# A change to a kernel

A Trainium2 kernel in Tile. Each change is traced through the code before it is run; then its result is given, and at the end why.

## The inputs

From the reference program:

~~~python
D_MODEL = 1024
BATCH = 1
SEQ = 1024
DEPTH = 1
DEC_BATCH = 1
DEC_SEQ = 1024
PAST_LEN = 128
N_MEM = 256
DA_HEADS = 4
DA_DH = D_MODEL // 16
DA_DV = 2 * DA_DH
DA_W = DA_HEADS * DA_DV
CV_W = D_MODEL // 4
CONV_K = 3
MX_HEADS = 4
MX_DH = D_MODEL // 16
MX_W = MX_HEADS * MX_DH
MIX_W = DA_W + CV_W + MX_W
QK_W = 2 * DA_HEADS * DA_DH
SPLITS = (QK_W, QK_W, DA_W, DA_W, CV_W, CV_W, CV_W, CV_W, MX_W, MX_W)
IN_W = sum(SPLITS)
ROPE_THETA = 500000.0
ROT_DIM = DA_DH // 4
Q_BLOCK = 128
ALPHA = (2 * DEPTH) ** 0.25
BETA = (8 * DEPTH) ** -0.25
LN_EPS = 1e-5
kernel_name = "hybrid_diffattn_shortconv_memxattn_encoder"
_first_inputs = setup_inputs
_narrow_inputs = setup_inputs
~~~

The reference program's inputs, by name, type and shape:

~~~text
x_prompt: float32 [1, 1024, 1024]
x_sample: float32 [1, 1024, 1024]
mem_prompt: float32 [1, 256, 1024]
mem_sample: float32 [1, 256, 1024]
in_ln_g: float32 [1024]
in_ln_b: float32 [1024]
w_in: float32 [1, 1024, 3584]
w_mem_kv: float32 [1, 1024, 512]
lam_q1: float32 [1, 64]
lam_k1: float32 [1, 64]
lam_q2: float32 [1, 64]
lam_k2: float32 [1, 64]
subln_g: float32 [1, 128]
conv_w: float32 [1, 3, 256]
w_o: float32 [1, 1024, 1024]
ln_g: float32 [1, 1024]
ln_b: float32 [1, 1024]
~~~

## The kernel

This version passes the check below.

~~~python
import heapq
import math
from contextlib import ExitStack
import numpy as np
import concourse.bass as bass
import concourse.tile as tile
from concourse import mybir
from concourse.masks import make_identity
from concourse._compat import with_exitstack
F32 = mybir.dt.float32
F32R = mybir.dt.float32r
AF = mybir.ActivationFunctionType
ALU = mybir.AluOpType
AX = mybir.AxisListType
PSUM = bass.MemoryType.PSUM
DRAM = bass.MemoryType.DRAM
P = 128
D = 1024
S = 1024
HS = 512
KB = D // P
H = 4
DH = 64
NMEM = 256
ROT = 16
THETA = 500000.0
ALPHA = 2.0 ** 0.25
EPS = 1e-5
LAM_INIT = 0.8 - 0.6 * math.exp(0.0)
QSCALE = DH ** -0.5
Q0, K0, V0, G0 = 0, 512, 1024, 1536
CB, CC, CH, CG = 2048, 2304, 2560, 2816
QM, GM = 3072, 3328
MKV = 3584
SETS = (("A", 1), ("B", 1), ("N", 6), ("V", 4), ("G", 4), ("CB", 2), ("CC", 2), ("CH", 2), ("CG", 2),
        ("QM", 2), ("GM", 2), ("MK", 2), ("MV", 2))
TILE = {}
for _n, _c in SETS:
    for _j in range(_c):
        TILE[_n, _j] = len(TILE)
NT = len(TILE)
def column_order():
    hc = np.arange(8)[:, None] * DH
    tiles = []
    for off in (0, ROT // 2):
        x = (hc + off + np.arange(ROT // 2)[None, :]).reshape(-1)
        tiles.append(np.concatenate([Q0 + x, K0 + x]))
    rest = (hc + ROT + np.arange(DH - ROT)[None, :]).reshape(-1)
    tiles.extend(np.concatenate([Q0 + rest, K0 + rest]).reshape(6, P))
    for base, n in ((V0, 4), (G0, 4), (CB, 2), (CC, 2), (CH, 2), (CG, 2), (QM, 2), (GM, 2), (MKV, 4)):
        for j in range(n):
            tiles.append(base + j * P + np.arange(P))
    return np.concatenate(tiles)
def rope_tables():
    inv = (np.float32(THETA) ** (-np.arange(0, ROT, 2, dtype=np.float32) / np.float32(ROT))).astype(np.float32)
    ang = np.arange(S, dtype=np.float32)[:, None] * inv[None, :]
    out = np.zeros((2, P, 2, HS), np.float32)
    for i, f in enumerate((np.cos, np.sin)):
        t = f(ang).astype(np.float32).T
        full = np.tile(t, (16, 1))
        full[:64] *= np.float32(QSCALE)
        out[0, :, i] = full[:, :HS]
        out[1, :, i] = full[:, HS:]
    return out
class Flow:
    def __init__(self):
        self.t, self.n, self.due = 0.0, 0, []
    def pe(self, ns):
        self.t += ns
        while self.due and self.due[0][0] <= self.t:
            heapq.heappop(self.due)[2]()
    def after(self, ns, fn):
        done = []
        def once():
            if not done:
                done.append(True)
                fn()
        self.n += 1
        heapq.heappush(self.due, (self.t + ns, self.n, once))
        return once
    def flush(self):
        while self.due:
            self.t = max(self.t, self.due[0][0])
            heapq.heappop(self.due)[2]()
@with_exitstack
def encoder(ctx, tc, x0, x1, xt1, memt, wt, wo, cols, lam4, rope, ln_rows, y0, y1):
    nc = tc.nc
    X, Y = (x0, x1), (y0, y1)
    fl = Flow()
    after = fl.after
    ctx.enter_context(tc.manual_schedule())
    pool = ctx.enter_context(tc.tile_pool(name="sb", bufs=1))
    dram = ctx.enter_context(tc.tile_pool(name="dr", bufs=1, space=DRAM))
    psS = ctx.enter_context(tc.tile_pool(name="psS", bufs=2, space=PSUM))
    psF = ctx.enter_context(tc.tile_pool(name="psF", bufs=1, space=PSUM))
    psT = ctx.enter_context(tc.tile_pool(name="psT", bufs=1, space=PSUM))
    psO = ctx.enter_context(tc.tile_pool(name="psO", bufs=1, space=PSUM))
    BUFS = dict(wraw=2, wh=2, wl=2, raw=2, kst=3, qraw=2, qd=3, vh=2, vl=2, e0=8, e1=2, th=2, tl=2,
                ev=4, gt=2, og=2, sq=1, rb=1, xt=2, cu=1, cy=1, small=16)
    def sb(shape, dt, tag, name):
        return pool.tile(shape, dt, tag=tag, name=name, bufs=BUFS.get(tag, 1))
    dma = nc.sync.dma_start
    V, G, A, T = nc.vector, nc.gpsimd, nc.scalar, nc.tensor
    def hi_of(out, x, scale=1.0):
        G.tensor_scalar(out, x, scale, 1.0, op0=ALU.mult, op1=ALU.mult)
    def lo_of(out, x, hi, eng=None):
        (eng or V).tensor_tensor(out, x, hi.bitcast(F32), op=ALU.subtract)
    def flat(t, offset, ap):
        return bass.AP(tensor=t.tensor, offset=t.offset + offset, ap=ap)
    const = {}
    def constants():
        ident = const["ident"] = pool.tile([P, P], F32, name="ident")
        make_identity(nc, ident)
        ones = const["ones"] = pool.tile([P, 1], F32, name="ones")
        G.memset(ones, 1.0)
        mhalf = const["mhalf"] = pool.tile([P, 8], F32, name="mhalf")
        G.memset(mhalf, -0.5)
        ccol = const["ccol"] = pool.tile([P, 32], F32, name="ccol")
        dma(ccol, cols)
        lamt = const["lamt"] = sb([P, 4, DH], F32, "rb", "lamt")
        dma(lamt, flat(lam4, 0, [[0, P], [DH, 4], [1, DH]]))
    def small_constants():
        ccol, lamt = const["ccol"], const["lamt"]
        gain = const["gain"] = pool.tile([P, 1], F32, name="gain")
        V.tensor_scalar(gain, ccol[:, 22:23], 0.5 * (1.0 - LAM_INIT), None, op0=ALU.mult)
        cwh = const["cwh"] = pool.tile([P, 2, 3], F32, name="cwh")
        V.tensor_scalar(cwh, ccol[:, 16:22].rearrange("p (j k) -> p j k", j=2), 0.5, None, op0=ALU.mult)
        lpr = sb([P, 2, DH], F32, "sq", "lpr")
        V.tensor_tensor(lpr[:, 0], lamt[:, 0], lamt[:, 1], op=ALU.mult)
        V.tensor_tensor(lpr[:, 1], lamt[:, 2], lamt[:, 3], op=ALU.mult)
        ls = pool.tile([P, 2], F32, name="ls")
        V.reduce_sum(ls, lpr, axis=AX.X)
        le = pool.tile([P, 2], F32, name="le")
        A.activation(le, ls, AF.Exp)
        lam = const["lam"] = pool.tile([P, 1], F32, name="lam")
        V.tensor_scalar(lam, le[:, 0:1], le[:, 1:2], LAM_INIT, op0=ALU.subtract, op1=ALU.add)
    def dt_(shape, name):
        return dram.tile(shape, F32, name=name)
    qk_d = [dt_([16, DH, S], f"qk{g}") for g in range(2)]
    g_d = [dt_([H, P, S], f"gate{g}") for g in range(2)]
    qm_d = [dt_([2, P, S], f"qm{g}") for g in range(2)]
    gm_d = [dt_([2, P, S], f"gm{g}") for g in range(2)]
    km_d = dt_([2, P, 2 * NMEM], "km")
    vm_d = dt_([4, P, NMEM], "vm")
    mix_d = [[dt_([KB, P, HS], f"mix{g}_{i}") for i in range(2)] for g in range(2)]
    st_d = dt_([2, S], "st")
    stats = [pool.tile([P, 8, 2], F32, name=f"st{g}") for g in range(2)]
    hT = {}
    def new_hT(half):
        for k in range(KB):
            for n in "hl":
                hT[n, k, half] = sb([P, HS], F32R, f"{n}{k}_{half}", f"hT{n}{k}_{half}")
    def row_stats(g, t, xt):
        st = stats[g]
        bs = sb([P, 2, 6], F32, "small", "bs")
        for j in range(2):
            V.bn_stats(bs[:, j, :], xt[:, j * HS:(j + 1) * HS])
        mv = sb([P, 2], F32, "small", "mv")
        V.bn_aggr(mv, bs)
        ve = sb([P, 1], F32, "small", "ve")
        G.tensor_scalar(ve, mv[:, 1:2], 1.0, EPS, op0=ALU.mult, op1=ALU.add)
        G.tensor_tensor(st[:, t, 1:2], ve, const["mhalf"][:, 0:1], op=ALU.pow)
        G.tensor_scalar(st[:, t, 0:1], mv[:, 0:1], -1.0, 1.0, op0=ALU.mult, op1=ALU.mult)
    xs = []
    def load_x(t):
        xs.append(sb([P, D], F32, ("kst", "kst", "kst", "qd", "qd", "qd", "e1", "e1")[t], "x"))
        dma(xs[t], X[0][t * P:(t + 1) * P, :])
    def norm_tile(t):
        row_stats(0, t, xs[t])
        st = stats[0]
        V.tensor_scalar(xs[t], xs[t], st[:, t, 0:1], st[:, t, 1:2], op0=ALU.add, op1=ALU.mult)
    def norm_transpose(half, kb):
        gcol, bcol = const["ccol"][:, 0:8], const["ccol"][:, 8:16]
        pt = psT.tile([P, HS], F32, tag="t", name="pt")
        for i in range(4):
            T.transpose(pt[:, i * P:(i + 1) * P], xs[4 * half + i][:, kb * P:(kb + 1) * P], const["ident"])
        hf = sb([P, HS], F32, "ev", "hf")
        A.activation(hf, pt, AF.Identity, bias=bcol[:, kb:kb + 1], scale=gcol[:, kb:kb + 1])
        hi_of(hT["h", kb, half], hf)
        lo_of(hT["l", kb, half], hf, hT["h", kb, half])
        fl.pe(440)
    def stats_step(t):
        x = sb([P, D], F32, "raw", "xs")
        dma(x, X[1][t * P:(t + 1) * P, :])
        def run():
            row_stats(1, t, x)
            if t == 7:
                for i in range(2):
                    after(2000, lambda i=i: dma(flat(st_d, i * S, [[1, P], [P, 8]]), stats[1][:, :, i]))
        after(5000, run)
    def second_norm(half, gap):
        gcol, bcol = const["ccol"][:, 0:8], const["ccol"][:, 8:16]
        rows = sb([P, 2, HS], F32, "cu" if half else "cy", "strow")
        dma(rows, flat(st_d, half * HS, [[0, P], [S, 2], [1, HS]]))
        new_hT(half)
        c = slice(half * HS, half * HS + HS)
        def step(kb):
            x = sb([P, HS], F32, "xt", "xt")
            dma(x, xt1[kb * P:(kb + 1) * P, c])
            hi, lo = hT["h", kb, half], hT["l", kb, half]
            after(2300, lambda: V.tensor_tensor(x, x, rows[:, 0], op=ALU.add))
            after(3000, lambda: G.tensor_tensor(x, x, rows[:, 1], op=ALU.mult))
            after(4100, lambda: A.activation(x, x, AF.Identity, bias=bcol[:, kb:kb + 1], scale=gcol[:, kb:kb + 1]))
            after(4800, lambda: hi_of(hi, x))
            after(5400, lambda: lo_of(lo, x, hi))
        for kb in range(KB):
            after(kb * gap, lambda kb=kb: step(kb))
    raws, split = {}, {}
    def weights_load(key):
        if key not in raws:
            raw = sb([P, D], F32, "wraw", "wraw")
            dma(raw, wt[TILE[key]])
            raws[key] = raw
    def weights_split(key):
        if key not in split:
            weights_load(key)
            raw = raws.pop(key)
            wh = sb([P, D], F32R, "wh", "wh")
            wl = sb([P, D], F32R, "wl", "wl")
            hi_of(wh, raw)
            lo_of(wl, raw, wh, G)
            split[key] = wh, wl
    class Fillers:
        def __init__(self, items):
            self.items = items
            self.i = self.k = self.bank = 0
            self.tiles = [(it[0], it[1]) if it[0] not in ("do", "out") else None for it in items]
        def done(self):
            return self.i >= len(self.items)
        def ahead(self, i):
            out = []
            for key in self.tiles[i:]:
                if key is not None and (not out or out[-1] != key):
                    out.append(key)
                if len(out) == 3:
                    break
            return out
        def step(self):
            while not self.done() and self.items[self.i][0] == "do":
                self.items[self.i][1]()
                self.i += 1
            if self.done():
                return False
            name, j, g, half = self.items[self.i]
            if name == "out":
                outs[8 * g + j].passes(half, self.k)
                self.k += 1
                if self.k == KB:
                    self.i += 1
                    self.k = 0
                return True
            key = (name, j)
            if self.k == 0:
                keys = self.ahead(self.i)
                for old in [o for o in split if o not in keys[:2]]:
                    del split[old]
                for n in keys[:2]:
                    weights_split(n)
                if len(keys) > 2:
                    weights_load(keys[2])
                self.ps = self.next_bank(f"p{name}")
            wh, wl = split[key]
            kb, ps = self.k, self.ps
            k = slice(kb * P, (kb + 1) * P)
            if name in ("MK", "MV"):
                hh, hl = memh[kb][:, 0], memh[kb][:, 1]
            else:
                hh, hl = hT["h", kb, half], hT["l", kb, half]
            T.matmul(ps, wh[:, k], hh, start=kb == 0, stop=False)
            T.matmul(ps, wh[:, k], hl, start=False, stop=False)
            T.matmul(ps, wl[:, k], hh, start=False, stop=kb == KB - 1)
            self.k += 1
            if self.k == KB:
                self.i += 1
                self.k = 0
                EVAC[name](ps, j, g, half)
            fl.pe(650)
            return True
        def next_bank(self, name):
            self.bank ^= 1
            return psF.tile([P, HS], F32, tag=f"f{self.bank}", name=name)
        def side_bank(self, shape, name):
            return psF.tile(shape, F32, tag=f"f{self.bank ^ 1}", name=name)
        def left(self):
            return sum(KB for it in self.items[self.i:] if it[0] != "do") - self.k
    def store(dst, src, ns=1500):
        after(ns, lambda: dma(dst, src))
    rot = {}
    def evac_a(ps, j, g, half):
        cs = sb([P, 2, HS], F32, "raw", "cs")
        dma(cs, rope[half])
        t = [sb([P, HS], F32, "ev", f"rt{i}") for i in range(2)]
        V.tensor_tensor(t[0], ps, cs[:, 0], op=ALU.mult)
        V.tensor_tensor(t[1], ps, cs[:, 1], op=ALU.mult)
        rot["a"] = cs, t
    def evac_b(ps, j, g, half):
        cs, t = rot["a"]
        u = [sb([P, HS], F32, "ev", f"ru{i}") for i in range(2)]
        V.tensor_tensor(u[0], ps, cs[:, 1], op=ALU.mult)
        V.tensor_tensor(u[1], ps, cs[:, 0], op=ALU.mult)
        G.tensor_tensor(t[0], t[0], u[0], op=ALU.subtract)
        G.tensor_tensor(t[1], u[1], t[1], op=ALU.add)
        for i in range(2):
            store(qk_d[g][:, 48 + 8 * i:56 + 8 * i, half * HS:half * HS + HS], t[i], 2500)
    def evac_n(ps, j, g, half):
        s = sb([P, HS], F32, "ev", "qks")
        A.activation(s, ps, AF.Copy, scale=QSCALE if j < 3 else 1.0)
        r, i = 0, j // 3
        while r < P:
            n, o = divmod((j % 3) * P + r, 48)
            cnt = min(48 - o, P - r)
            store(qk_d[g][8 * i + n, o:o + cnt, half * HS:half * HS + HS], s[r:r + cnt, :])
            r += cnt
    vhl = {}
    def evac_v(ps, j, g, half):
        s = sb([P, HS], F32, "ev", "vs")
        A.activation(s, ps, AF.Copy)
        if half == 0:
            vhl[g, j] = (sb([P, 8, P], F32R, "vh", "vh"), sb([P, 8, P], F32R, "vl", "vl"))
        vh, vl = (t[:, 4 * half:4 * half + 4, :] for t in vhl[g, j])
        def turn():
            pt = fillers.side_bank([P, 4, P], "pvt")
            for i in range(4):
                T.transpose(pt[:, i, :], s[:, i * P:(i + 1) * P], const["ident"])
            A.activation(vh, pt, AF.Copy)
            lo_of(vl, pt, vh)
            fl.pe(440)
        extra.append((fl.t + 2000, turn))
    def silu2(out, ps):
        th = sb([P, HS], F32, "ev", "tanh")
        A.activation(th, ps, AF.Tanh, scale=0.5)
        V.scalar_tensor_tensor(out, th, 1.0, ps, op0=ALU.add, op1=ALU.mult)
    def evac_gate(dst):
        def go(ps, j, g, half):
            s = sb([P, HS], F32, "ev", "gs")
            silu2(s, ps)
            store(dst[g][j, :, half * HS:half * HS + HS], s, 2500)
        return go
    def evac_qm(ps, j, g, half):
        s = sb([P, HS], F32, "ev", "qms")
        A.activation(s, ps, AF.Copy, scale=QSCALE)
        store(qm_d[g][j, :, half * HS:half * HS + HS], s)
    cv = {}
    def evac_cc(ps, j, g, half):
        s = sb([P, HS], F32, "ev", "ccs")
        A.activation(s, ps, AF.Copy)
        cv["c", half] = s
    def evac_ch(ps, j, g, half):
        if half == 0:
            cv["u"] = sb([P, S + 2], F32, "cu", "u")
            G.memset(cv["u"][:, 0:1], 0.0)
            G.memset(cv["u"][:, S + 1:S + 2], 0.0)
        u = cv["u"]
        V.tensor_tensor(u[:, 1 + half * HS:1 + half * HS + HS], ps, cv["c", half], op=ALU.mult)
        if half == 1:
            y = cv["y"] = sb([P, S], F32, "cy", "yc")
            cwh = const["cwh"]
            G.tensor_scalar(y, u[:, 0:S], cwh[:, j, 0:1], 1.0, op0=ALU.mult, op1=ALU.mult)
            V.scalar_tensor_tensor(y, u[:, 1:S + 1], cwh[:, j, 1:2], y, op0=ALU.mult, op1=ALU.add)
            V.scalar_tensor_tensor(y, u[:, 2:S + 2], cwh[:, j, 2:3], y, op0=ALU.mult, op1=ALU.add)
    def evac_cb(ps, j, g, half):
        y = cv["y"][:, half * HS:half * HS + HS]
        V.tensor_tensor(y, ps, y, op=ALU.mult)
    def evac_cg(ps, j, g, half):
        s2 = sb([P, HS], F32, "ev", "s2")
        silu2(s2, ps)
        G.tensor_tensor(s2, s2, cv["y"][:, half * HS:half * HS + HS], op=ALU.mult)
        store(mix_d[g][half][4 + j], s2, 3000)
    memh = []
    def load_mem(kb):
        raw = sb([P, HS], F32, ("th", "tl", "og", "gt")[kb % 4], "mraw")
        dma(raw, memt[kb])
        memh.append([sb([P, 2, HS], F32R, "e0", "memh"), raw])
    def split_mem(kb):
        t, raw = memh[kb]
        A.activation(t[:, 0], raw, AF.Copy)
        lo_of(t[:, 1], raw, t[:, 0])
        memh[kb] = t
    def evac_mk(ps, j, g, half):
        s = sb([P, HS], F32, "ev", "mks")
        A.activation(s, ps, AF.Copy)
        store(km_d[j], s)
    def evac_mv(ps, j, g, half):
        s = sb([P, HS], F32, "ev", "mvs")
        A.activation(s, ps, AF.Copy)
        def turn():
            pt = fillers.side_bank([P, 4, P], "pmt")
            for i in range(4):
                T.transpose(pt[:, i, :], s[:, i * P:(i + 1) * P], const["ident"])
            o = sb([P, 4, P], F32, "ev", "mvo")
            A.activation(o, pt, AF.Copy)
            fl.pe(440)
            store(vm_d.rearrange("t p c -> p t c")[:, :, j * P:(j + 1) * P], o)
        extra.append((fl.t + 2000, turn))
    EVAC = dict(A=evac_a, B=evac_b, N=evac_n, V=evac_v, G=evac_gate(g_d), CB=evac_cb, CC=evac_cc, CH=evac_ch,
                CG=evac_cg, QM=evac_qm, GM=evac_gate(gm_d), MK=evac_mk, MV=evac_mv)
    extra = []
    def run_extra():
        while extra and min(extra, key=lambda x: x[0])[0] <= fl.t:
            nxt = min(extra, key=lambda x: x[0])
            extra.remove(nxt)
            nxt[1]()
    class Job:
        def __init__(self, g, h, half):
            self.g, self.h, self.half = g, h, half
            self.mem = h is None
            self.tiles, self.qd, self.k, self.late = [], {}, None, []
        def load_keys(self):
            g, h = self.g, self.h
            if self.mem:
                self.kraw = sb([P, 4, NMEM], F32, "raw", "kmraw")
                for i in range(2):
                    dma(self.kraw[i * DH:(i + 1) * DH],
                        flat(km_d, g * NMEM, [[2 * NMEM, DH], [DH * 2 * NMEM, 4], [1, NMEM]]))
                self.vraw = sb([P, 2, NMEM], F32, "raw", "vmraw")
                dma(self.vraw, vm_d[2 * g:2 * g + 2].rearrange("t p c -> p t c"))
            else:
                self.kraw = []
                for c in range(2):
                    raw = sb([P, S], F32, "raw", "kraw")
                    dma(raw, flat(qk_d[g], (8 + 2 * h + c) * DH * S, [[0, 2], [S, DH], [1, S]]))
                    self.kraw.append(raw)
        def split_keys(self, c):
            if self.mem:
                if c == 0:
                    ks = sb([P, 4, NMEM], F32R, "kst", "kmst")
                    hi_of(ks, self.kraw)
                    lo_of(ks[64:128], self.kraw[64:128], ks[64:128])
                    self.k = [ks]
                else:
                    v = sb([P, 8, 2, DH], F32R, "kst", "vmst")
                    raw = self.vraw.rearrange("p t (h d) -> p (t h) d", d=DH)
                    hi_of(v[:, :, 0, :], raw)
                    lo_of(v[:, :, 1, :], raw, v[:, :, 0, :])
                    self.k.append(v)
            else:
                if c == 0:
                    self.k = []
                ks = sb([P, S], F32R, "kst", "kst")
                hi_of(ks, self.kraw[c])
                lo_of(ks[64:128, :], self.kraw[c][64:128, :], ks[64:128, :])
                self.k.append(ks)
        def load_q(self, i):
            if self.mem:
                raw = sb([P, 4, P], F32, "qraw", "qmraw")
                for r in range(2):
                    dma(raw[r * DH:(r + 1) * DH],
                        flat(qm_d[self.g], self.half * HS + i * P, [[S, DH], [DH * S, 4], [1, P]]))
            else:
                raw = sb([P, HS], F32, "qraw", "qraw")
                dma(raw, flat(qk_d[self.g], (2 * self.h + i) * DH * S + self.half * HS, [[0, 2], [S, DH], [1, HS]]))
            self.qd[i] = raw
        def split_q(self, i):
            raw = self.qd[i]
            qd = sb([P, 2] + list(raw.shape[1:]), F32R, "qd", "qd")
            hi_of(qd[:, 0], raw)
            lo_of(qd[:, 1], raw, qd[:, 0])
            self.qd[i] = qd
        def load_gates(self):
            self.gt = []
            for p in range(2 if self.mem else 1):
                gt = sb([P, HS], F32, "gt", "gt")
                src = gm_d[self.g][p] if self.mem else g_d[self.g][self.h]
                dma(gt, src[:, self.half * HS:self.half * HS + HS])
                self.gt.append(gt)
        def score(self, qt, c):
            ps = psS.tile([P, S], F32, tag="s", name="ps")
            if self.mem:
                for h in range(H):
                    for t in range(2):
                        T.matmul(ps[:, h * NMEM:(h + 1) * NMEM], self.qd[qt][:, t, h, :], self.k[0][:, h, :],
                                 start=t == 0, stop=t == 1)
                mx = sb([P, 4], F32, "small", "mxm")
                V.tensor_reduce(mx, ps.rearrange("p (h m) -> p h m", h=4), AX.X, ALU.max, negate=True)
                e = sb([P, S], F32, "e0", "em")
                sm = sb([P, 4], F32, "small", "smm")
                for h in range(H):
                    s = slice(h * NMEM, (h + 1) * NMEM)
                    A.activation(e[:, s], ps[:, s], AF.Exp, bias=mx[:, h:h + 1], accum_out=sm[:, h:h + 1])
                r = sb([P, 4], F32, "small", "rm")
                def norm():
                    V.reciprocal(r, sm)
                    for h in range(H):
                        s = slice(h * NMEM, (h + 1) * NMEM)
                        G.tensor_scalar(e[:, s], e[:, s], r[:, h:h + 1], 1.0, op0=ALU.mult, op1=ALU.mult)
                self.late.append(after(2500, norm))
                self.tiles.append(e)
                fl.pe(900)
                return
            if c == 0:
                self.sm = sb([P, 2], F32, "small", "sm")
                self.mx = sb([P, 2], F32, "small", "mx")
                self.e = []
            for j in range(2):
                for t in range(2):
                    T.matmul(ps[:, j * HS:j * HS + HS], self.qd[c][:, t, qt * P:(qt + 1) * P],
                             self.k[c][:, j * HS:j * HS + HS], start=t == 0, stop=t == 1)
            mx, sm = self.mx, self.sm
            V.tensor_reduce(mx[:, c:c + 1], ps, AX.X, ALU.max, negate=True)
            ec = sb([P, S], F32, f"e{c}", f"e{c}")
            A.activation(ec, ps, AF.Exp, bias=mx[:, c:c + 1], accum_out=sm[:, c:c + 1])
            self.e.append(ec)
            if c == 1:
                e = self.e
                r = sb([P, 2], F32, "small", "r")
                def scale():
                    V.reciprocal(r, sm)
                    G.tensor_scalar(e[1], e[1], r[:, 1:2], const["lam"], op0=ALU.mult, op1=ALU.mult)
                    self.late.append(after(1000, lambda: V.scalar_tensor_tensor(
                        e[0], e[0], r[:, 0:1], e[1], op0=ALU.mult, op1=ALU.subtract)))
                self.late.append(after(2500, scale))
                self.tiles.append(e[0])
            fl.pe(860)
        def turn(self, u):
            while self.late:
                self.late.pop(0)()
            pt = psT.tile([P, HS], F32, tag="t", name="pt")
            for i in range(4):
                T.transpose(pt[:, i * P:(i + 1) * P], self.tiles[i][:, u * P:(u + 1) * P], const["ident"])
            th = sb([P, HS], F32R, "th", "th")
            A.activation(th, pt, AF.Copy)
            tl = sb([P, HS], F32R, "tl", "tl")
            lo_of(tl, pt, th)
            self.t = th, tl
            fl.pe(440)
        def av(self, u):
            th, tl = self.t
            if self.mem:
                h, kb = u // 2, u % 2
                if kb == 0:
                    self.po = psO.tile([P, HS], F32, tag="o", name="po")
                v = self.k[1][:, kb * 4 + h].rearrange("p s d -> p (s d)")
                T.matmul(self.po, v, th, start=kb == 0, stop=False)
                T.matmul(self.po, v, tl, start=False, stop=kb == 1)
                if kb == 1:
                    self.end_mem(h)
                fl.pe(432)
            else:
                if u == 0:
                    self.po = psO.tile([P, HS], F32, tag="o", name="po")
                vh, vl = vhl[self.g, self.h]
                T.matmul(self.po, vh[:, u, :], th, start=u == 0, stop=False)
                T.matmul(self.po, vl[:, u, :], th, start=False, stop=False)
                T.matmul(self.po, vh[:, u, :], tl, start=False, stop=u == 7)
                fl.pe(648)
                if u == 7:
                    self.end_head()
        def end_mem(self, h):
            po, p, r0 = self.po, h // 2, (h % 2) * DH
            bot = sb([DH, HS], F32, "sq", "bot")
            A.activation(bot, po[DH:P, :], AF.Copy)
            if h % 2 == 0:
                self.og = sb([P, HS], F32, "og", "ogm")
            og = self.og
            V.tensor_tensor(og[r0:r0 + DH, :], po[0:DH, :], bot, op=ALU.add)
            if h % 2 == 1:
                gt = self.gt[p]
                V.scalar_tensor_tensor(og, og, 0.5, gt, op0=ALU.mult, op1=ALU.mult)
                store(mix_d[self.g][self.half][6 + p], og)
        def end_head(self):
            po = self.po
            self.sq = sb([P, HS], F32, "sq", "sq")
            A.activation(self.sq, po, AF.Square)
            self.og = sb([P, HS], F32, "og", "og")
            V.scalar_tensor_tensor(self.og, po, const["gain"], self.gt[0], op0=ALU.mult, op1=ALU.mult)
        def rms(self):
            if self.mem:
                return
            pr = fillers.side_bank([P, 4], "pr")
            for i in range(4):
                T.matmul(pr[:, i:i + 1], self.sq[:, i * P:(i + 1) * P], const["ones"], start=True, stop=True)
            ms = sb([P, 4], F32, "small", "ms")
            V.tensor_scalar(ms, pr, 1.0 / P, EPS, op0=ALU.mult, op1=ALU.add)
            rs = sb([P, 4], F32, "small", "rs")
            G.tensor_tensor(rs, ms, const["mhalf"][:, 0:4], op=ALU.pow)
            g, h, half, og = self.g, self.h, self.half, self.og
            rd = dram.tile([4, P], F32, name=f"rd{g}_{h}_{half}")
            rb = sb([P, HS], F32, "rb", "rb")
            def back():
                dma(rd.rearrange("i p -> p i"), rs)
                dma(rb, flat(rd, 0, [[0, P], [1, HS]]))
            after(1500, back)
            def fin():
                G.tensor_tensor(og, og, rb, op=ALU.mult)
                store(mix_d[g][half][h], og)
            after(8000, fin)
            fl.pe(100)
    def job_steps(job, before, nxt):
        prev, prev2 = before
        out = []
        def add(*fns):
            out.append([f for f in fns if f])
        def pf(fn, *a):
            return lambda: fn(*a)
        def av(j, u):
            return pf(j.av, u) if j else None
        def tu(u):
            return pf(prev.turn, u) if prev else None
        new_head = nxt and not (nxt.g == job.g and nxt.h == job.h)
        for s in range(4):
            if job.mem:
                sc = [[pf(job.score, s, 0)], []]
                if s < 3:
                    sc[1].append(pf(job.split_q, s + 1))
                    if s < 2:
                        sc[1].append(pf(job.load_q, s + 2))
            else:
                sc = [[pf(job.score, s, c)] for c in range(2)]
            if s == 1:
                if prev:
                    sc[0].append(prev.load_gates)
                if nxt and new_head:
                    sc[0].append(nxt.load_keys)
            if s == 2 and nxt:
                sc[1].append(pf(nxt.load_q, 0))
                sc[1].append(pf(nxt.load_q, 1))
                if new_head:
                    sc[1].append(pf(nxt.split_keys, 0))
            if s == 3 and nxt:
                sc[0].append(pf(nxt.split_q, 0))
                if new_head:
                    sc[1].append(pf(nxt.split_keys, 1))
                else:
                    sc[1].append(lambda: setattr(nxt, "k", job.k))
                if not nxt.mem:
                    sc[1].append(pf(nxt.split_q, 1))
            add(*sc[0])
            if s == 0:
                add(av(prev2, 7), tu(0))
            else:
                add(av(prev, 2 * s - 1), tu(2 * s))
            add(*sc[1])
            add(pf(prev2.rms) if prev2 and s == 0 else None, av(prev, 2 * s), tu(2 * s + 1))
        return [x for x in out if x]
    def run(steps, fillers, until):
        total = fillers.left() - sum(KB for it in fillers.items[until:] if it[0] != "do")
        done = 0
        for n, step in enumerate(steps):
            for fn in step:
                fn()
            while done < total * (n + 1) // len(steps):
                fillers.step()
                done += 1
                run_extra()
    W = {}
    def load_wo(n):
        for kb in range(KB):
            raw = sb([P, HS], F32, "ev", "woraw")
            dma(raw, wo[kb * P:(kb + 1) * P, n * HS:(n + 1) * HS])
            wh = sb([P, HS], F32R, f"h{kb}_{n}", f"woh{kb}_{n}")
            hi_of(wh, raw)
            wl = sb([P, HS], F32R, f"l{kb}_{n}", f"wol{kb}_{n}")
            lo_of(wl, raw, wh)
            W[kb, n] = wh, wl
    def load_rows():
        rows = []
        for i, tag in enumerate(("wh", "wl", "wh", "wl")):
            r = sb([P, D], F32, tag, f"lnrow{i}")
            dma(r, flat(ln_rows, i * D, [[0, P], [1, D]]))
            rows.append(r)
        for i in range(2):
            G.tensor_scalar(rows[i], rows[i], ALPHA, 1.0, op0=ALU.mult, op1=ALU.mult)
        W["rows"] = rows
    class Out:
        def __init__(self, g, t):
            self.g, self.t, self.next = g, t, None
        def load(self):
            g, t = self.g, self.t
            self.mr = sb([P, KB, P], F32, "wraw", "mraw")
            dma(self.mr, mix_d[g][t // 4].rearrange("k p c -> p k c")[:, :, (t % 4) * P:(t % 4 + 1) * P])
            self.xt = sb([P, D], F32, "raw", "xr")
            dma(self.xt, X[g][t * P:(t + 1) * P, :])
        def prepare(self):
            tags = ("e1", "e1") if self.t % 2 else ("vh", "vl")
            self.mh = sb([P, KB, P], F32R, tags[0], "mixh")
            hi_of(self.mh, self.mr)
            self.ml = sb([P, KB, P], F32R, tags[1], "mixl")
            lo_of(self.ml, self.mr, self.mh)
            xt, st = self.xt, stats[self.g]
            ag, ab = W["rows"][0:2]
            G.tensor_scalar(xt, xt, st[:, self.t, 0:1], st[:, self.t, 1:2], op0=ALU.add, op1=ALU.mult)
            V.tensor_tensor(xt, xt, ag, op=ALU.mult)
            G.tensor_tensor(xt, xt, ab, op=ALU.add)
        def passes(self, n, kb):
            if kb == 0:
                self.ps = fillers.next_bank("pout")
                if n == 1 and self.next:
                    self.next.prepare()
                if n == 0 and self.next and (self.g or self.t):
                    self.next.load()
            wh, wl = W[kb, n]
            for ti, (a, b) in enumerate(((self.mh, wh), (self.mh, wl), (self.ml, wh))):
                T.matmul(self.ps, a[:, kb, :], b, start=kb == 0 and ti == 0, stop=kb == KB - 1 and ti == 2)
            if kb == KB - 1:
                c = slice(n * HS, n * HS + HS)
                V.tensor_tensor(self.xt[:, c], self.ps, self.xt[:, c], op=ALU.add)
                if n == 0:
                    self.bs = sb([P, 2, 6], F32, "small", "bso")
                V.bn_stats(self.bs[:, n, :], self.xt[:, c])
                if n == 1:
                    self.finish()
            fl.pe(650)
        def finish(self):
            lg, lb = W["rows"][2:4]
            mv = sb([P, 2], F32, "small", "mvo")
            V.bn_aggr(mv, self.bs)
            ve = sb([P, 1], F32, "small", "veo")
            G.tensor_scalar(ve, mv[:, 1:2], 1.0, EPS, op0=ALU.mult, op1=ALU.add)
            G.tensor_tensor(ve, ve, const["mhalf"][:, 0:1], op=ALU.pow)
            y = sb([P, D], F32, "e0", "yt")
            for n in range(2):
                c = slice(n * HS, n * HS + HS)
                V.scalar_tensor_tensor(y[:, c], self.xt[:, c], mv[:, 0:1], lg[:, c], op0=ALU.subtract, op1=ALU.mult)
            for n in range(2):
                c = slice(n * HS, n * HS + HS)
                V.scalar_tensor_tensor(y[:, c], y[:, c], ve, lb[:, c], op0=ALU.mult, op1=ALU.add)
                dma(Y[self.g][self.t * P:(self.t + 1) * P, c], y[:, c])
    def items(g, names, halves):
        return [(n.rstrip("0123456789"), int(n.lstrip("ABCGHKMNQV") or 0), g, half)
                for n in names.split() for half in halves]
    first = "A B N0 N3 V0"
    last = "QM0 QM1 GM0 GM1 G3"
    both = (0, 1)
    plan = [
        [(0, "N1 N4", both)], [(0, "V1 N2 N5", both)], [(0, "G1 CC0 CH0", both)], [(0, "V2 CB0 CG0", both)],
        [(0, "G2 CC1 CH1", both)], [(0, "V3 CB1 CG1", both)], [(0, last, (0,))], [(0, last, (1,))],
        [(1, first, (0,)), (1, first, (1,))], [(1, "G0 N1", both)],
        [(1, "N4 N2", both)], [(1, "V1 N5", both)], [(1, "G1 CC0 CH0", both)], [(1, "V2 CB0 CG0", both)],
        [(1, "G2 CC1 CH1", both)], [(1, "V3 CB1 CG1", both)], [(1, last, (0,))], [(1, last, (1,))],
    ]
    its = [("MK", 0, 0, 0), ("MK", 1, 0, 0), ("MV", 0, 0, 0), ("MV", 1, 0, 0)]
    its += items(0, first, (0,)) + items(0, first + " G0", (1,)) + items(0, "G0", (0,))
    n_first = len(its)
    until = []
    for group in plan:
        for g, names, halves in group:
            its += items(g, names, halves)
        until.append(len(its))
    for g in range(2):
        for t in range(8):
            its += [("out", t, g, n) for n in range(2)]
    until += [until[-1] + 2, until[-1] + 4]
    fillers = Fillers(its)
    jobs = [Job(g, h, half) for g in range(2) for h in (0, 1, 2, 3, None) for half in range(2)]
    outs = [Out(g, t) for g in range(2) for t in range(8)]
    for a, b in zip(outs, outs[1:]):
        a.next = b
    weights_load(("MK", 0))
    constants()
    for kb in range(KB):
        load_mem(kb)
    for t in range(4):
        load_x(t)
    weights_load(("MK", 1))
    weights_split(("MK", 0))
    for kb in range(KB):
        split_mem(kb)
    new_hT(0)
    new_hT(1)
    for t in range(4):
        norm_tile(t)
    small_constants()
    for t in range(4):
        extra.append((500 + 1500 * t, lambda t=t: load_x(4 + t)))
    for kb in range(KB):
        extra.append((10500 + 900 * kb, lambda kb=kb: norm_transpose(0, kb)))
    for t in range(4):
        extra.append((20000 + 1500 * t, lambda t=t: norm_tile(4 + t)))
    for kb in range(KB):
        extra.append((32000 + 1800 * kb, lambda kb=kb: norm_transpose(1, kb)))
    while fillers.i < n_first:
        fillers.step()
        run_extra()
        if fillers.k == 4 and fillers.i == n_first - 3:
            jobs[0].load_keys()
            jobs[0].load_q(0)
            jobs[0].load_q(1)
        if fillers.k == 6 and fillers.i == n_first - 2:
            for c in range(2):
                jobs[0].split_keys(c)
                jobs[0].split_q(c)
    before = [None, None]
    for n, job in enumerate(jobs):
        if n in (3, 4, 5, 6):
            for i in range(2):
                stats_step(2 * (n - 3) + i)
        if n in (7, 8):
            second_norm(n - 7, 3300)
        if n in (17, 18):
            load_wo(n - 17)
        if n == 18:
            load_rows()
            outs[0].load()
            outs[1].load()
            outs[0].prepare()
        run(job_steps(job, before, jobs[n + 1] if n + 1 < len(jobs) else None), fillers, until[n])
        before = [job, before[0]]
    last_job = jobs[-1]
    last_job.load_gates()
    last_job.turn(0)
    for u in range(8):
        for k in range(5):
            fillers.step()
        if u == 0:
            before[1].av(7)
        last_job.av(u)
        if u < 7:
            last_job.turn(u + 1)
    while not fillers.done():
        fillers.step()
    fl.flush()
def kernel(x_prompt, x_sample, mem_prompt, mem_sample, in_ln_g, in_ln_b, w_in, w_mem_kv,
           lam_q1, lam_k1, lam_q2, lam_k2, subln_g, conv_w, w_o, ln_g, ln_b):
    import concourse.bacc as bacc
    from concourse.bass_utils import run_bass_kernel_spmd
    def a(v):
        return np.asarray(v)
    w = np.concatenate([a(w_in)[0], a(w_mem_kv)[0]], axis=1)
    wt = w[:, column_order()].reshape(KB, P, NT, P).transpose(2, 1, 0, 3).reshape(NT, P, KB * P)
    memt = np.concatenate([a(mem_prompt)[0].T, a(mem_sample)[0].T], axis=1).reshape(KB, P, 2 * NMEM)
    cols = np.zeros((P, 32), np.float32)
    cols[:, 0:8] = a(in_ln_g).reshape(KB, P).T
    cols[:, 8:16] = a(in_ln_b).reshape(KB, P).T
    cols[:, 16:22] = a(conv_w)[0].reshape(3, 2, P).transpose(2, 1, 0).reshape(P, 6)
    cols[:, 22] = a(subln_g)[0]
    lam4 = np.concatenate([a(lam_q1), a(lam_k1), a(lam_q2), a(lam_k2)], axis=0)
    ln_rows = np.stack([a(in_ln_g), a(in_ln_b), a(ln_g).reshape(-1), a(ln_b).reshape(-1)])
    arrays = {
        "x0": a(x_prompt)[0], "x1": a(x_sample)[0], "xt1": a(x_sample)[0].T, "memt": memt, "wt": wt,
        "wo": a(w_o)[0], "cols": cols, "lam4": lam4, "rope": rope_tables(), "ln_rows": ln_rows,
    }
    arrays = {f"in_{n}": np.ascontiguousarray(v) for n, v in arrays.items()}
    nc = bacc.Bacc("TRN2", target_bir_lowering=False, num_devices=1, dynamic_dma_scratch_size=1024)
    args = [nc.dram_tensor(n, v.shape, mybir.dt.from_np(v.dtype), kind="ExternalInput").ap() for n, v in arrays.items()]
    args += [nc.dram_tensor(f"out_{i}", (S, D), F32, kind="ExternalOutput").ap() for i in range(2)]
    with tile.TileContext(nc) as tc:
        encoder(tc, *args)
    r = run_bass_kernel_spmd(nc, [arrays], core_ids=[0])
    return tuple(r.results[0][f"out_{i}"].reshape(1, S, D) for i in range(2))
~~~

## The check

Each version is built for the chip and then run in the instruction-level simulator with its race detector on. The run must end, and the outputs must be finite and agree with the reference within bounds. A version can fail by a data race, a semaphore race, a deadlock, NaN or inf, wrong values, a read of memory that it has not written, or a refusal by the build. The simulator fills memory that was never written with NaN and refuses most reads of bytes that still belong to an earlier tile. Tile gives a tile its slot at its first write; tiles of one tag take their slots in the order in which the code first writes them, while other ready work may be reordered; a deadlock over slots is found when the kernel is built.

## Change 1, to the kernel above

~~~diff
--- before.py
+++ after.py
@@ -395,11 +395,13 @@
     EVAC = dict(A=evac_a, B=evac_b, N=evac_n, V=evac_v, G=evac_gate(g_d), CB=evac_cb, CC=evac_cc, CH=evac_ch,
                 CG=evac_cg, QM=evac_qm, GM=evac_gate(gm_d), MK=evac_mk, MV=evac_mv)
     extra = []
-    def run_extra():
-        while extra and min(extra, key=lambda x: x[0])[0] <= fl.t:
-            nxt = min(extra, key=lambda x: x[0])
-            extra.remove(nxt)
-            nxt[1]()
+    def run_extra(force=False):
+        while extra and (force or 4 <= fillers.k):
+            due = min(extra, key=lambda x: x[0])
+            if not force and due[0] > fl.t:
+                return
+            extra.remove(due)
+            due[1]()
     class Job:
         def __init__(self, g, h, half):
             self.g, self.h, self.half = g, h, half
@@ -563,9 +565,8 @@
             A.activation(self.sq, po, AF.Square)
             self.og = sb([P, HS], F32, "og", "og")
             V.scalar_tensor_tensor(self.og, po, const["gain"], self.gt[0], op0=ALU.mult, op1=ALU.mult)
+            extra.append((fl.t + 4000, self.rms))
         def rms(self):
-            if self.mem:
-                return
             pr = fillers.side_bank([P, 4], "pr")
             for i in range(4):
                 T.matmul(pr[:, i:i + 1], self.sq[:, i * P:(i + 1) * P], const["ones"], start=True, stop=True)
@@ -630,9 +631,9 @@
             else:
                 add(av(prev, 2 * s - 1), tu(2 * s))
             add(*sc[1])
-            add(pf(prev2.rms) if prev2 and s == 0 else None, av(prev, 2 * s), tu(2 * s + 1))
+            add(av(prev, 2 * s), tu(2 * s + 1))
         return [x for x in out if x]
-    def run(steps, fillers, until):
+    def run(steps, until):
         total = fillers.left() - sum(KB for it in fillers.items[until:] if it[0] != "do")
         done = 0
         for n, step in enumerate(steps):
@@ -642,16 +643,21 @@
                 fillers.step()
                 done += 1
                 run_extra()
+        run_extra(True)
     W = {}
-    def load_wo(n):
-        for kb in range(KB):
+    def load_wo(n, gap):
+        def step(kb):
             raw = sb([P, HS], F32, "ev", "woraw")
             dma(raw, wo[kb * P:(kb + 1) * P, n * HS:(n + 1) * HS])
             wh = sb([P, HS], F32R, f"h{kb}_{n}", f"woh{kb}_{n}")
-            hi_of(wh, raw)
             wl = sb([P, HS], F32R, f"l{kb}_{n}", f"wol{kb}_{n}")
-            lo_of(wl, raw, wh)
             W[kb, n] = wh, wl
+            def split():
+                hi_of(wh, raw)
+                lo_of(wl, raw, wh)
+            after(2500, split)
+        for kb in range(KB):
+            after(kb * gap, lambda kb=kb: step(kb))
     def load_rows():
         rows = []
         for i, tag in enumerate(("wh", "wl", "wh", "wl")):
@@ -684,10 +690,10 @@
         def passes(self, n, kb):
             if kb == 0:
                 self.ps = fillers.next_bank("pout")
-                if n == 1 and self.next:
-                    self.next.prepare()
-                if n == 0 and self.next and (self.g or self.t):
+                early = self.g == 0 and self.t < 2
+                if self.next and (n == 0 if not early else (self.t, n) == (1, 1)):
                     self.next.load()
+                    after(4500, self.next.prepare)
             wh, wl = W[kb, n]
             for ti, (a, b) in enumerate(((self.mh, wh), (self.mh, wl), (self.ml, wh))):
                 T.matmul(self.ps, a[:, kb, :], b, start=kb == 0 and ti == 0, stop=kb == KB - 1 and ti == 2)
@@ -725,8 +731,9 @@
         [(0, "N1 N4", both)], [(0, "V1 N2 N5", both)], [(0, "G1 CC0 CH0", both)], [(0, "V2 CB0 CG0", both)],
         [(0, "G2 CC1 CH1", both)], [(0, "V3 CB1 CG1", both)], [(0, last, (0,))], [(0, last, (1,))],
         [(1, first, (0,)), (1, first, (1,))], [(1, "G0 N1", both)],
-        [(1, "N4 N2", both)], [(1, "V1 N5", both)], [(1, "G1 CC0 CH0", both)], [(1, "V2 CB0 CG0", both)],
-        [(1, "G2 CC1 CH1", both)], [(1, "V3 CB1 CG1", both)], [(1, last, (0,))], [(1, last, (1,))],
+        [(1, "N4 N2", both)], [(1, "V1 N5", both)], [(1, "G1 CC0 CH0", both)], [(1, "V2 CB0", both)],
+        [(1, "CG0 G2", both)], [(1, "V3 CC1 CH1", both)], [(1, "QM0 QM1 G3", both)],
+        [(1, "GM0 GM1 CB1 CG1", (0,))], [(1, "GM0 GM1 CB1 CG1", (1,))],
     ]
     its = [("MK", 0, 0, 0), ("MK", 1, 0, 0), ("MV", 0, 0, 0), ("MV", 1, 0, 0)]
     its += items(0, first, (0,)) + items(0, first + " G0", (1,)) + items(0, "G0", (0,))
@@ -736,41 +743,47 @@
         for g, names, halves in group:
             its += items(g, names, halves)
         until.append(len(its))
+    its += [("out", 0, 0, 0), ("out", 1, 0, 0), ("out", 0, 0, 1), ("out", 1, 0, 1)]
+    until.append(until[-1] + 2)
     for g in range(2):
         for t in range(8):
-            its += [("out", t, g, n) for n in range(2)]
-    until += [until[-1] + 2, until[-1] + 4]
+            if g or t > 1:
+                its += [("out", t, g, n) for n in range(2)]
     fillers = Fillers(its)
+    early = []
     jobs = [Job(g, h, half) for g in range(2) for h in (0, 1, 2, 3, None) for half in range(2)]
     outs = [Out(g, t) for g in range(2) for t in range(8)]
     for a, b in zip(outs, outs[1:]):
         a.next = b
     weights_load(("MK", 0))
-    constants()
     for kb in range(KB):
         load_mem(kb)
+    weights_load(("MK", 1))
+    constants()
     for t in range(4):
         load_x(t)
-    weights_load(("MK", 1))
     weights_split(("MK", 0))
     for kb in range(KB):
         split_mem(kb)
+    weights_split(("MK", 1))
     new_hT(0)
     new_hT(1)
     for t in range(4):
         norm_tile(t)
     small_constants()
     for t in range(4):
-        extra.append((500 + 1500 * t, lambda t=t: load_x(4 + t)))
+        after(2500 + 1500 * t, lambda t=t: load_x(4 + t))
     for kb in range(KB):
-        extra.append((10500 + 900 * kb, lambda kb=kb: norm_transpose(0, kb)))
+        early.append((9500 + 900 * kb, lambda kb=kb: norm_transpose(0, kb)))
     for t in range(4):
-        extra.append((20000 + 1500 * t, lambda t=t: norm_tile(4 + t)))
+        after(20000 + 1500 * t, lambda t=t: norm_tile(4 + t))
     for kb in range(KB):
-        extra.append((32000 + 1800 * kb, lambda kb=kb: norm_transpose(1, kb)))
+        early.append((32000 + 1800 * kb, lambda kb=kb: norm_transpose(1, kb)))
     while fillers.i < n_first:
         fillers.step()
         run_extra()
+        while early and early[0][0] <= fl.t:
+            early.pop(0)[1]()
         if fillers.k == 4 and fillers.i == n_first - 3:
             jobs[0].load_keys()
             jobs[0].load_q(0)
@@ -783,17 +796,18 @@
     for n, job in enumerate(jobs):
         if n in (3, 4, 5, 6):
             for i in range(2):
-                stats_step(2 * (n - 3) + i)
+                after(8000 + 16000 * i, lambda t=2 * (n - 3) + i: stats_step(t))
         if n in (7, 8):
             second_norm(n - 7, 3300)
-        if n in (17, 18):
-            load_wo(n - 17)
-        if n == 18:
+        if n in (18, 19):
+            load_wo(n - 18, 1500)
+        if n == 19:
             load_rows()
             outs[0].load()
             outs[1].load()
             outs[0].prepare()
-        run(job_steps(job, before, jobs[n + 1] if n + 1 < len(jobs) else None), fillers, until[n])
+            outs[1].prepare()
+        run(job_steps(job, before, jobs[n + 1] if n + 1 < len(jobs) else None), until[n])
         before = [job, before[0]]
     last_job = jobs[-1]
     last_job.load_gates()
~~~

### Trace

1. The hunks in order.
- `run_extra` gains `force` and otherwise needs `fillers.k >= 4`. It touches the psF side bank.
- `end_head` queues `rms` in `extra` at +4000, and the step list loses its `rms` call. `run` ends with `run_extra(True)`.
- `load_wo` spreads its steps through `after`, with the split at +2500. Tags are `ev` and `h*/l*`.
- `Out.passes` loads the next tile and prepares it at +4500. Tags are `wraw`, `raw`, `vh`/`vl`, `e1`.
- The plan for g=1 is regrouped and the first four out items are reordered.
- The startup order of loads changes. `load_x(4+t)` and `norm_tile(4+t)` go through `after`, the norm transposes through `early`.
- `stats_step` runs at 8000 and 24000 after the start of jobs 3 to 6, in tag `raw` (2 slots).
- `load_wo` moves to n = 18 and 19; the rows and first outs move to n = 19.

2. `rms` and the side bank. Does `side_bank` take a bank with a live accumulation? It uses `self.bank ^ 1`, while the open group is in `self.bank`. At k >= 4 the other bank's evacuation was already written when its item ended. A forced call comes after the last pass counted by `until`, so k = 0 and the last group is evacuated. `self.sq` and `self.og` are used before the next `end_head`: job objects differ, and the forced call empties `extra` within the run. Mem jobs never call `end_head`, so dropping the `self.mem` test is harmless. That suspicion ends there.

3. Plan length. Groups for g=0 number 8 and for g=1 they are 2 + 4 + 3 + 2 = 11, making 19. One more `until.append` gives 20 for 20 jobs. The four early outs cover t = 0 and 1 of g=0, and the loop skips exactly those. The counts agree.

4. Regrouped fillers. V3 is still in group 15. Its first `vh` write replaces (1,1), whose last read is `av(prev2, 7)` in step 1 of job 15; the V3 evacuation comes at pass 8, in step 2. G2 ends group 14 and its store goes out 2500 later, while `load_gates` in job 15 is at step 4, after 12 passes. QM for both halves is in group 16, before `load_q` in job 17. GM half 0 is in group 17, half 1 in group 18, each before its gates load. CG0 reads `y` in group 14, before CH1 rewrites `cy` in group 15. These orders hold.

5. `load_wo`. At n = 18 only half 1 items remain, so the `h*_0` and `l*_0` slots have no later reader. Steps end at 10500 and splits near 13000, inside job 18's 32 passes (20800 ns). At n = 19 half 1 is finished and `W[kb, 1]` is first needed after job 19, whose 16 passes alone take 10400, with four scores adding 3600 and the turns and AV more. The names exist in time.

6. `stats_step` and tag `raw`. `BUFS` has `raw=2`. The old code wrote both x tiles at the start of the job and read them at +5000. Now the second comes at 24000. In job 3 the next job is job 4, `h` goes from 1 to 2, so `new_head` is true: `nxt.load_keys` writes two `raw` tiles in step 4. They are released by `split_keys(0)` in step 10 and `split_keys(1)` in step 14. Can the x tiles fit between these?

7. Times in job 3 from its start. Group 3 is `V2 CB0 CG0`, both halves, 48 passes, 3 per step. A score step costs 860 + 1950 = 2810; an AV/turn step 648 + 440 + 1950 = 3038; four steps cost 11696. Pass 8 ends at 5848 + 860 + 1300 = 8008, so the first `stats_step` runs there and its `run` is due at 13008. At pass 12 (11696, k = 4) `rms` adds 100 and the V2 turn 440, so step 4 starts at 12236. Its score moves the clock to 13096, which emits the first `row_stats` before `load_keys`. The first x tile is clear.

8. The second x tile. Steps 4 to 7 add 11696, and the second V2 turn 440, so step 8 starts at 24372. The event at 24000 has then popped: `dma(x, X[1]...)` is written as the fourth `raw` tile after x, kraw0 and kraw1. Both slots hold kraw0 and kraw1. Its DMA therefore needs kraw0's last reader.

9. Order of that reader against `run`. The x `run` is due about 29000 to 29400. Step 8 ends at 27182 and step 9 at 30220, so `V.bn_stats(... xt ...)` is emitted in step 9. Step 10 first scores (31080), then calls `split_keys(0)`, with `lo_of(ks[64:128, :], self.kraw[c][64:128, :], ...)` on its default engine `V`. The margin is over 1500 ns of the flow clock, more than a rounding of one `pe` call.

10. The cycle. `bn_stats` waits for the x DMA. The x DMA waits for a `raw` slot. The slot is freed only after `lo_of` of kraw0 on VectorE. That `lo_of` stands behind `bn_stats` in VectorE's order, and the Trainium skill's PSUM page says the VectorE queue is strict FIFO. Could kraw1 free a slot instead? Its split is in step 14, also later with a VectorE `lo_of`. Could reordering help? The kernel enters `tc.manual_schedule()`, so the written order is presumably what each engine receives; those lines of the builder are not printed. The old placement had no such inversion: both x tiles were read at +5000, before step 4.

11. Repetition. Job 5 also has a new head next and 48 passes (`V3 CB1 CG1`), so the same pattern recurs. Jobs 4 and 6 call no `load_keys` and are safe.

12. Remaining places. `outs[0].prepare` at n = 19 takes the `vh` slot of (1,2), whose reads ended in job 17, and `outs[1].prepare` takes `e1`, free after job 17's tiles. Startup loads keep their `kst`, `qd` and `e1` tags, and `MK1` is split before its first item. Neither precedes the finding.

13. Weighing. The foremost fault is the slot cycle on `raw` in job 3, fixed by the emission order and found when slots are given. No finite-value fault or unwritten read was found ahead of it. The forecast is a deadlock; the remaining doubt is whether manual scheduling lets the later `lo_of` pass the blocked `bn_stats`.

Verdict before the run: it deadlocks (chance of passing: 12 in 100).

### Result

The version deadlocked.

~~~text
DeadlockException: Deadlock detected!
Tile xs_2341 (needed by I-2342, InstDMACopy from kernel.py::184) is waiting for a slot of tag 'raw' of pool 'sb' (bufs=2); all of that tag's slots are held by kraw_2244, kraw_2246.
If the tiles on a line above must be live at the same time, raise bufs= for their tag or give some of them another tag.
  line 850, in kernel: with tile.TileContext(nc) as tc:
~~~

## Trying a fix

Step 10 found it: xs_2341 is the second x tile of step 8, and kraw_2244 and kraw_2246 hold both slots of tag raw, bufs=2. Job 5 repeats it, per step 11. Both x tiles must be read before load_keys; starting at 0 and 4000 keeps the stagger.

~~~diff
--- before.py
+++ after.py
@@ -797,5 +797,5 @@
         if n in (3, 4, 5, 6):
             for i in range(2):
-                after(8000 + 16000 * i, lambda t=2 * (n - 3) + i: stats_step(t))
+                after(4000 * i, lambda t=2 * (n - 3) + i: stats_step(t))
         if n in (7, 8):
             second_norm(n - 7, 3300)
~~~

In jobs 3 and 5 the second x tile is issued near 4548 and its bn_stats is emitted near 9746, while load_keys comes after 12000, so VectorE no longer blocks the release of the slots. Two slots hold both x tiles. The remaining risk is a later fault hidden so far: woraw at job 18 just fits the four ev slots, with wo6 taking the last one. That leaves moderate doubt. Chance of passing: 77 in 100.

The patched version passed the check.

The run confirms the cure, though not on a chip: both x tiles are read before `load_keys` takes `raw`, in jobs 3 and 5 alike. The 16000 spacing shrinks to 4000 and the first load moves from 8000 to 0. "must be read before load_keys" is too strong: by the code, another tag with room would serve. The `woraw` count was not tested alone.

## Why change 1 failed

A delayed load must not wait for a slot whose last reader stands behind the load's own reader on one engine. The `after` times set the order in which the code emits the two, `tc.manual_schedule()` presumably keeps it on each engine (its lines are not printed), and the Trainium skill's PSUM page calls the VectorE queue strict FIFO. Before the change, both `stats_step` calls came at the job's start, with their reads due 5000 later, ahead of `load_keys`.

On a chip. The build stops while the instructions are being ordered, so no program exists and nothing reaches a chip.

The trace in hindsight. The forecast was right, and by the right cause. Steps 6 to 10 decided it. Recounted, 8008, 12236, 13096, 24372, 27182, 30220 and 31080 all stand, and the due time of the second `run` is 29372, inside the range given. Step 10 leaned on unprinted builder lines with "presumably"; the result agrees with it. Step 11's recurrence in job 5 is sound by the code but was not seen, since the build stopped first. The closings of steps 2 to 5 and 12 are not tested by this failure; the patched version keeps those changes and passes.

To carry over. When a load is delayed by a timer under a fixed emission order, list every tile of its tag written between the old and new times, and check that a slot's last reader is emitted before the delayed load's own reader on the same in-order engine, and that it does not wait for the load by any other path.
